# Splitting the RG-LRU branch's scan from its squaring and output gating, and moving the second half of that work later in the layer's step order

A Trainium2 kernel in Tile, reviewed for correctness before it was run.

## The reference

~~~python
import jax, jax.numpy as jnp
from jax import lax
import numpy as np
D_MODEL = 1024
BATCH = 1
SEQ = 512
DEPTH = 2
GROUP_W = D_MODEL // 2
HEAD_DIM = 64
N_HEADS = GROUP_W // HEAD_DIM
D_MIX = 3 * GROUP_W
NORM_EPS = 1e-6
DECAY_LORA = 64
ICL_LORA = 64
RWKV_IN = 3 * GROUP_W + DECAY_LORA + ICL_LORA
GN_EPS = 64e-5
CONV_W = 4
LRU_C = 8.0
Q_LORA = D_MODEL // 4
KV_LORA = D_MODEL // 8
QK_NOPE = 64
QK_ROPE = 32
V_DIM = HEAD_DIM
ROPE_BASE = 10000.0
Q_BLOCK = 128
SPLITS = (RWKV_IN, GROUP_W, GROUP_W, GROUP_W, Q_LORA, KV_LORA, QK_ROPE, GROUP_W)
D_IN = RWKV_IN + GROUP_W + GROUP_W + GROUP_W + Q_LORA + KV_LORA + QK_ROPE + GROUP_W
kernel_name = "hybrid_rwkv7_rglru_mla_heads"
def _split_points(sizes):
    pts, acc = [], 0
    for s in sizes[:-1]:
        acc += s
        pts.append(acc)
    return pts
def rms_norm(x, g, eps=NORM_EPS):
    xf = x.astype(jnp.float32)
    y = xf * lax.rsqrt(jnp.mean(xf * xf, axis=-1, keepdims=True) + eps)
    return (y * g.astype(jnp.float32)).astype(x.dtype)
def token_shift(u):
    return jnp.pad(u[:, :-1], ((0, 0), (1, 0), (0, 0)))
def rwkv7_mix(u, mu, w0, w2, a0, a2, k_k, k_a, r_k, lnx_g, lnx_b):
    B, T, _ = u.shape
    u = u.astype(jnp.float32)
    u = u + mu * (token_shift(u) - u)
    r, k, v, wl, al = jnp.split(u, _split_points((GROUP_W, GROUP_W, GROUP_W, DECAY_LORA, ICL_LORA)), axis=-1)
    log_w = -jax.nn.softplus(-(w0 + jnp.tanh(wl) @ w2)) - 0.5
    decay = jnp.exp(-jnp.exp(log_w))
    a = jax.nn.sigmoid(a0 + al @ a2)
    heads = lambda t: t.reshape(B, T, N_HEADS, HEAD_DIM)
    kk = heads(k * k_k)
    kk = kk / jnp.maximum(jnp.sqrt(jnp.sum(kk * kk, axis=-1, keepdims=True)), 1e-12)
    k = k * (1.0 + (a - 1.0) * k_a)
    r_h, w_h, k_h, v_h, a_h = heads(r), heads(decay), heads(k), heads(v), heads(a)
    b_h = kk * a_h
    def step(S, inp):
        r_t, w_t, k_t, v_t, kk_t, b_t = inp
        sa = jnp.einsum('bhij,bhj->bhi', S, kk_t)
        S = S * w_t[:, :, None, :] - sa[..., None] * b_t[:, :, None, :] + v_t[..., None] * k_t[:, :, None, :]
        return S, jnp.einsum('bhij,bhj->bhi', S, r_t)
    xs = tuple(jnp.swapaxes(t, 0, 1) for t in (r_h, w_h, k_h, v_h, kk, b_h))
    S0 = jnp.zeros((B, N_HEADS, HEAD_DIM, HEAD_DIM), jnp.float32)
    _, y = lax.scan(step, S0, xs)
    y = jnp.swapaxes(y, 0, 1)
    mean = jnp.mean(y, axis=-1, keepdims=True)
    var = jnp.mean(jnp.square(y - mean), axis=-1, keepdims=True)
    y = ((y - mean) * lax.rsqrt(var + GN_EPS)).reshape(B, T, GROUP_W) * lnx_g + lnx_b
    bonus = jnp.sum(r_h * k_h * r_k, axis=-1, keepdims=True) * v_h
    return y + bonus.reshape(B, T, GROUP_W)
def rglru_mix(u, conv_w, conv_b, ga_w, ga_b, gx_w, gx_b, lam):
    B, T, _ = u.shape
    uf = u.astype(jnp.float32)
    up = jnp.pad(uf, ((0, 0), (CONV_W - 1, 0), (0, 0)))
    xc = conv_b + sum(up[:, j:j + T] * conv_w[j] for j in range(CONV_W))
    xb = xc.reshape(B, T, N_HEADS, HEAD_DIM)
    gate_r = jax.nn.sigmoid(jnp.einsum('bthi,hij->bthj', xb, ga_w).reshape(B, T, GROUP_W) + ga_b)
    gate_i = jax.nn.sigmoid(jnp.einsum('bthi,hij->bthj', xb, gx_w).reshape(B, T, GROUP_W) + gx_b)
    log_a = -LRU_C * gate_r * jax.nn.softplus(-lam)
    a = jnp.exp(log_a)
    bx = jnp.sqrt(-jnp.expm1(2.0 * log_a)) * (gate_i * xc)
    def combine(lhs, rhs):
        a_l, b_l = lhs
        a_r, b_r = rhs
        return a_l * a_r, a_r * b_l + b_r
    _, h = lax.associative_scan(combine, (a, bx), axis=1)
    return h
def apply_rope(x, cos, sin):
    half = x.shape[-1] // 2
    x1, x2 = x[..., :half], x[..., half:]
    return jnp.concatenate([x1 * cos - x2 * sin, x1 * sin + x2 * cos], axis=-1)
def mla_mix(q_lat, kv_lat, k_rope, q_norm_g, w_uq, kv_norm_g, w_ukv, cos, sin):
    B, T, _ = q_lat.shape
    q = (rms_norm(q_lat, q_norm_g) @ w_uq).reshape(B, T, N_HEADS, QK_NOPE + QK_ROPE)
    q_nope, q_rope = q[..., :QK_NOPE], q[..., QK_NOPE:]
    kv = (rms_norm(kv_lat, kv_norm_g) @ w_ukv).reshape(B, T, N_HEADS, QK_NOPE + V_DIM)
    k_nope, v = kv[..., :QK_NOPE], kv[..., QK_NOPE:]
    q_rope = apply_rope(q_rope, cos[:, None, :], sin[:, None, :])
    k_rope = apply_rope(k_rope, cos, sin)
    scale = (QK_NOPE + QK_ROPE) ** -0.5
    nb = T // Q_BLOCK
    qn_b = jnp.swapaxes(q_nope.reshape(B, nb, Q_BLOCK, N_HEADS, QK_NOPE), 0, 1)
    qr_b = jnp.swapaxes(q_rope.reshape(B, nb, Q_BLOCK, N_HEADS, QK_ROPE), 0, 1)
    k_pos = jnp.arange(T)
    def block(args):
        qn, qr, start = args
        s = jnp.einsum('bqhd,bkhd->bhqk', qn, k_nope) + jnp.einsum('bqhr,bkr->bhqk', qr, k_rope)
        s = s.astype(jnp.float32) * scale
        q_pos = start + jnp.arange(Q_BLOCK)
        s = jnp.where(k_pos[None, :] <= q_pos[:, None], s, -jnp.inf)
        p = jax.nn.softmax(s, axis=-1).astype(v.dtype)
        return jnp.einsum('bhqk,bkhd->bqhd', p, v)
    o = lax.map(block, (qn_b, qr_b, jnp.arange(nb) * Q_BLOCK))
    return jnp.swapaxes(o, 0, 1).reshape(B, T, GROUP_W)
def setup_inputs(seed: int = 0) -> dict:
    key = jax.random.key(seed)
    ks = jax.random.split(key, 32)
    f32 = jnp.float32
    nrm = lambda k, shape, fan_in: jax.random.normal(k, shape, f32) * (fan_in ** -0.5)
    gain = lambda k, shape: 1.0 + 0.02 * jax.random.normal(k, shape, f32)
    small = lambda k, shape: 0.01 * jax.random.normal(k, shape, f32)
    u_lam = jax.random.uniform(ks[21], (DEPTH, GROUP_W), f32, 0.9, 0.999)
    a_lam = u_lam ** (1.0 / LRU_C)
    return {
        'x': jax.random.normal(ks[0], (BATCH, SEQ, D_MODEL), f32),
        'ln_g': gain(ks[1], (DEPTH, D_MODEL)),
        'w_in': nrm(ks[2], (DEPTH, D_MODEL, D_IN), D_MODEL),
        'rwkv_mu': jax.random.uniform(ks[3], (DEPTH, RWKV_IN), f32),
        'rwkv_w0': jax.random.uniform(ks[4], (DEPTH, GROUP_W), f32, -6.0, 1.0),
        'rwkv_w2': nrm(ks[5], (DEPTH, DECAY_LORA, GROUP_W), DECAY_LORA),
        'rwkv_a0': 0.1 * jax.random.normal(ks[6], (DEPTH, GROUP_W), f32),
        'rwkv_a2': nrm(ks[7], (DEPTH, ICL_LORA, GROUP_W), ICL_LORA),
        'rwkv_k_k': 0.85 + 0.05 * jax.random.normal(ks[8], (DEPTH, GROUP_W), f32),
        'rwkv_k_a': 1.0 + 0.05 * jax.random.normal(ks[9], (DEPTH, GROUP_W), f32),
        'rwkv_r_k': 0.1 * jax.random.normal(ks[10], (DEPTH, N_HEADS, HEAD_DIM), f32),
        'rwkv_lnx_g': gain(ks[11], (DEPTH, GROUP_W)),
        'rwkv_lnx_b': small(ks[12], (DEPTH, GROUP_W)),
        'lru_conv_w': nrm(ks[13], (DEPTH, CONV_W, GROUP_W), CONV_W),
        'lru_conv_b': small(ks[14], (DEPTH, GROUP_W)),
        'lru_ga_w': nrm(ks[15], (DEPTH, N_HEADS, HEAD_DIM, HEAD_DIM), HEAD_DIM),
        'lru_ga_b': small(ks[16], (DEPTH, GROUP_W)),
        'lru_gx_w': nrm(ks[17], (DEPTH, N_HEADS, HEAD_DIM, HEAD_DIM), HEAD_DIM),
        'lru_gx_b': small(ks[18], (DEPTH, GROUP_W)),
        'lru_lam': jnp.log(a_lam) - jnp.log1p(-a_lam),
        'lru_out_g': gain(ks[19], (DEPTH, GROUP_W)),
        'mla_q_norm_g': gain(ks[20], (DEPTH, Q_LORA)),
        'mla_w_uq': nrm(ks[22], (DEPTH, Q_LORA, N_HEADS * (QK_NOPE + QK_ROPE)), Q_LORA),
        'mla_kv_norm_g': gain(ks[23], (DEPTH, KV_LORA)),
        'mla_w_ukv': nrm(ks[24], (DEPTH, KV_LORA, N_HEADS * (QK_NOPE + V_DIM)), KV_LORA),
        'mla_out_g': gain(ks[25], (DEPTH, GROUP_W)),
        'w_out': nrm(ks[26], (DEPTH, D_MIX, D_MODEL), D_MIX),
        'final_g': gain(ks[27], (D_MODEL,)),
    }
def reference(x, ln_g, w_in, rwkv_mu, rwkv_w0, rwkv_w2, rwkv_a0, rwkv_a2, rwkv_k_k, rwkv_k_a, rwkv_r_k,
              rwkv_lnx_g, rwkv_lnx_b, lru_conv_w, lru_conv_b, lru_ga_w, lru_ga_b, lru_gx_w, lru_gx_b, lru_lam,
              lru_out_g, mla_q_norm_g, mla_w_uq, mla_kv_norm_g, mla_w_ukv, mla_out_g, w_out, final_g):
    T = x.shape[1]
    half = QK_ROPE // 2
    inv_freq = ROPE_BASE ** (-jnp.arange(half, dtype=jnp.float32) * 2.0 / QK_ROPE)
    ang = jnp.arange(T, dtype=jnp.float32)[:, None] * inv_freq[None, :]
    cos, sin = jnp.cos(ang), jnp.sin(ang)
    pts = _split_points(SPLITS)
    h = x
    for l in range(DEPTH):
        xn = rms_norm(h, ln_g[l])
        proj = xn @ w_in[l]
        u_a, z_a, u_b, z_b, q_lat, kv_lat, k_rope, z_c = jnp.split(proj, pts, axis=-1)
        y_a = rwkv7_mix(u_a, rwkv_mu[l], rwkv_w0[l], rwkv_w2[l], rwkv_a0[l], rwkv_a2[l], rwkv_k_k[l],
                        rwkv_k_a[l], rwkv_r_k[l], rwkv_lnx_g[l], rwkv_lnx_b[l]).astype(h.dtype)
        y_b = rms_norm(rglru_mix(u_b, lru_conv_w[l], lru_conv_b[l], lru_ga_w[l], lru_ga_b[l], lru_gx_w[l],
                                 lru_gx_b[l], lru_lam[l]), lru_out_g[l]).astype(h.dtype)
        y_c = rms_norm(mla_mix(q_lat, kv_lat, k_rope, mla_q_norm_g[l], mla_w_uq[l], mla_kv_norm_g[l],
                               mla_w_ukv[l], cos, sin), mla_out_g[l]).astype(h.dtype)
        y = jnp.concatenate([y_a * jax.nn.silu(z_a), y_b * jax.nn.silu(z_b), y_c * jax.nn.silu(z_c)], axis=-1)
        h = h + y @ w_out[l]
    return rms_norm(h, final_g)
_drawn_inputs = setup_inputs
def setup_inputs(seed=0):
    import zlib
    import numpy as np
    out = dict(_drawn_inputs(seed))
    spreads = {}
    factors = {'rwkv_a0': 2.811,
     'rwkv_k_k': 3.285,
     'rwkv_lnx_g': 6.437,
     'rwkv_lnx_b': 8.0,
     'lru_ga_b': 8.0,
     'lru_gx_b': 8.0,
     'lru_out_g': 6.324,
     'mla_q_norm_g': 7.491,
     'mla_kv_norm_g': 4.392,
     'mla_out_g': 6.368,
     'final_g': 3.12}
    for name, (base, spread) in spreads.items():
        noise = np.random.default_rng([zlib.crc32(name.encode()), seed]).standard_normal(out[name].shape)
        drawn = base * np.exp(spread * noise) if base else spread * noise
        out[name] = __import__('jax').numpy.asarray(drawn.astype(out[name].dtype))
    for name, factor in factors.items():
        out[name] = (out[name] * factor).astype(out[name].dtype)
    return out
~~~

## The kernel before

This version passed the check below.

Parts that the change does not touch are left out, as marked.

~~~python
from contextlib import ExitStack, nullcontext
import concourse.bass as bass
import concourse.tile as tile
from concourse import mybir
from concourse._compat import with_exitstack
F32 = mybir.dt.float32
F32R = mybir.dt.float32r
BF16 = mybir.dt.bfloat16
I32 = mybir.dt.int32
AF = mybir.ActivationFunctionType
ALU = mybir.AluOpType
AX = mybir.AxisListType
PSUM = bass.MemoryType.PSUM
T = 512
D = 1024
DEPTH = 2
NH = 8
EPS = 1e-6
GN_EPS = 64e-5
LAT = 416
NEG = -1e30
EH = 0.6065306597126334
_VEC = [
    ("mu", 13), ("w0", 4), ("a0", 4), ("k_k", 4), ("k_a", 4), ("r_k", 4), ("lnx_g", 4), ("lnx_b", 4),
    ("cw", 16), ("cb", 4), ("ga_b", 4), ("gx_b", 4), ("lam", 4), ("out_g", 4), ("mla_g", 4), ("qn_g", 2), ("kvn_g", 1), ("ln_g", 8),
]
VO = {}
_o = 0
for _n, _c in _VEC:
    VO[_n] = _o
    _o += _c
NV = _o
_CST = [("ident", 128), ("amask", 128), ("cen", 128)]
CO = {}
_o = 0
for _n, _c in _CST:
    CO[_n] = (_o, _o + _c)
    _o += _c
NCST = _o
@with_exitstack
def body(ctx, tc, x, wc, wl, wo, w2a2, gagx, wuq, wukv, vec, ln_g, fin_g, cst, out, depth=DEPTH):
    nc = tc.nc
    V, A, G = nc.vector, nc.scalar, nc.gpsimd
    P1 = ctx.enter_context(tc.tile_pool(name="p1", bufs=1))
    SB = ctx.enter_context(tc.tile_pool(name="sb", bufs=1))
    PS = ctx.enter_context(tc.tile_pool(name="ps", bufs=1, space=PSUM))
    DR = ctx.enter_context(tc.tile_pool(name="dr", bufs=1, space=bass.MemoryType.DRAM))
    cnt = [0]
    QS, QH = "sssssussussu", "sssus,ssssu,uuu,u sssus,ssssu,uuu,u sssus,ssssu,uuu,u u,uuu,uu,uuuuuuuu"
    BN = (0, 2, 0, 0)
    ORD1 = "M0 L0 L1 C0 M1 C1 P0 L2 O0 M2 U1 O1 C2 U2 P1 L3 M3 C3 U0 P2 O2"
    ORD2 = "G0 U3 G1 P3 G2 Z0 Z1 O3 G3 X0 f4 V0 V1 Z2 Q0 Q1 f0 V2 V3 f1 Q2 Q3 J0 f2 J1 K0 f3 W0 K1 W1 f5 W2 W3"
    ORD3 = "B0 H0 H1 A2 H2 c2 H3 A3 a2 H4 c3 H5 a3 H6 H7 B1 N0 t0 t6 t1 t2 t4 t5 t3 t7 T0 g0 g1 R0 Y0 g2 g3 T1"
    LO = "gi0uw12y3vcm"
    Q1 = "aoooottttaaaooookvvqvkqvkqkqqqqq"
    WA, WB, WC, WD, WE, WF = 1000, 2, 2, 5, 2, 1000
    def tl(tag, shape, dt=F32, bufs=1):
        cnt[0] += 1
        return SB.tile(list(shape), dt, tag=tag, name=f"{tag}_{cnt[0]}", bufs=bufs)
    def g2(shape=(128, 512)):
        return tl("g2", shape, F32, bufs=11)
    def c2(shape=(128, 512), dt=F32):
        return tl("c2", shape, dt, bufs=7)
    def c4(shape, dt=F32):
        return tl("c4", shape, dt, bufs=10)
    def c8(shape):
        return tl("c8", shape, F32, bufs=1)
    def am(shape):
        return tl("am", shape, F32, bufs=2)
    def sm(shape):
        return tl("sm", shape, F32, bufs=24)
    def ps(shape=(128, 512)):
        cnt[0] += 1
        return PS.tile(list(shape), F32, tag="ps", name=f"ps_{cnt[0]}", bufs=2)
    cks = PS.tile([128, 2, 512], F32, tag="ck", name="ck", bufs=1)
    ckn = [0]
    def ck(shape=(128, 512)):
        ckn[0] += 1
        n = 1
        for s in shape[1:]:
            n *= s
        o = cks[:, ckn[0] % 2, 0:n]
        if len(shape) == 3:
            return o.rearrange("p (a b) -> p a b", a=shape[1])
        if len(shape) == 4:
            return o.rearrange("p (a b c) -> p a b c", a=shape[1], b=shape[2])
        return o
    def acc(shape=(128, 512)):
        cnt[0] += 1
        return PS.tile(list(shape), F32, tag="acc", name=f"acc_{cnt[0]}", bufs=4)
    def spill():
        cnt[0] += 1
        return DR.tile([128, 512], F32, name=f"dr_{cnt[0]}")
    last = [None]
    cur = [None]
    SETS = {"S": "sigmoid_and_others", "E": "natural_log_exp_and_others", "Q": "sqrt_and_others"}
    NOSYNC = mybir.DependencyInfo(mybir.DependencyClass.NoSync, mybir.DependencyReason.DATA)
    SYNC = mybir.DependencyInfo(mybir.DependencyClass.Sync, mybir.DependencyReason.DATA)
    def chained(ins):
        ins = getattr(ins, "ins", ins)
        if last[0] is not None:
            tc.add_manual_dep(ins, last[0].name, NOSYNC, reason="table order")
        last[0] = ins
    PE = nc.tensor
    def act(out, in_, func, **kw):
        st = {AF.Sigmoid: "S", AF.Tanh: "S", AF.Sqrt: "Q"}.get(func, "E")
        if cur[0] != st:
            chained(A.preload_act_table_set(SETS[st]))
            cur[0] = st
        chained(A.activation(out=out, in_=in_, func=func, **kw))
    def copy(out, in_, **kw):
        i = A.activation(out=out, in_=in_, func=AF.Copy, **kw)
        return getattr(i, "ins", i)
    C = P1.tile([128, NCST], F32, name="C")
# ... lines 115 to 126 left out
    vecs = P1.tile([128, DEPTH, NV], F32, name="vecs")
    cmk = g2([128, 2, 128])
    raws, gb0, on1 = {}, c4([128, D]), g2([1, 128])
    G.memset(on1, 1.0)
    def raw_weights(j, hf):
        raws[j, hf] = tl("wr", [128, 512], F32, bufs=3)
        return nc.sync.dma_start(out=raws[j, hf], in_=wc[0, j, :, 4 * hf:4 * hf + 4, :].rearrange("p k c -> p (k c)"))
    loads = {
        "i": lambda: nc.scalar.dma_start(out=C[:, 0:128], in_=cst[:, 0:128]),
        "v": lambda: nc.sync.dma_start(out=vecs, in_=vec),
        "c": lambda: nc.sync.dma_start(out=C[:, 128:NCST], in_=cst[:, 128:NCST]),
        "g": lambda: nc.scalar.dma_start(out=gb0[0:1, :], in_=ln_g[0].unsqueeze(0)),
        "m": lambda: nc.sync.dma_start(out=cmk, in_=cst[:, NCST + 1280:NCST + 1536].rearrange("p (a b) -> p a b", a=2)),
        "u": lambda: raw_weights(12, 0),
        "w": lambda: raw_weights(12, 1),
        "y": lambda: raw_weights(0, 0),
    }
    queued = None
    for t in LO:
        with (tc.issue_after(queued) if queued is not None and t not in "gi" else nullcontext()):
            i = x_load(int(t)) if t.isdigit() else loads[t]()
        if t not in "gi":
# ... lines 149 to 152 left out
    bones = P1.tile([128, 128], F32R, name="bones")
    cmask = P1.tile([128, 128], F32, name="cmask")
    ones2 = P1.tile([128, 2], F32, name="ones2")
    G.memset(ones2, 1.0)
    smask = P1.tile([128, 8, 64], F32, name="smask")
    G.memset(smask, 1.0)
    G.memset(smask[:, :, 0:1], 0.0)
    omu = P1.tile([128, DEPTH, 13], F32, name="omu")
# ... lines 161 to 177 left out
    def weights(src, n=512, raw=None):
# ... lines 179 to 181 left out
        H = tl("wH", [128, n], F32R, bufs=4)
        L = tl("wL", [128, n], F32R, bufs=4)
        wn[0] += 1
        i = copy(H, raw)
        if behind:
            tc.add_manual_dep(i, behind.pop(0).name, NOSYNC, reason="issue order")
# ... lines 188 to 193 left out
    def h_half(tt, n):
        if n == 0:
            hss[tt] = sm([128, 2])
        junk = g2()
        A.activation(out=junk, in_=h[tt][:, n * 512:(n + 1) * 512], func=AF.Square, scale=1.0 / 32.0, accum_out=hss[tt][:, n:n + 1])
    def h_rstd(tt):
# ... lines 200 to 210 left out
    sp8 = P1.tile([128, DEPTH, 4], F32, name="sp8")
    nsp8 = P1.tile([128, DEPTH, 4], F32, name="nsp8")
# ... lines 213 to 231 left out
    def norm_gain(l, tt, n):
        hg[tt, n] = g2()
        (G, V)[n].tensor_tensor(out=hg[tt, n], in0=h[tt][:, n * 512:(n + 1) * 512], in1=xn[l][2][:, n * 512:(n + 1) * 512], op=ALU.mult)
    def norm_tile(l, tt):
# ... lines 236 to 238 left out
        for j in range(2):
            p = ps([128, 4, 128])
            if l == 0:
                s = slice(512 * j, 512 * j + 512)
                src = g2()
                scaled[0] = V.scalar_tensor_tensor(out=src, in0=h[tt][:, s], scalar=rs, in1=gb[j], op0=ALU.mult, op1=ALU.mult).ins
            else:
# ... lines 246 to 254 left out
    def keep_warm(o, n):
        w = smask.rearrange("p c s -> p (c s)")
        with tc.issue_after(warmed[0]):
            for _ in range(n):
                i = PE.matmul(o, w[:, 0:128], w[:, 0:256], start=True, stop=True).ins
# ... lines 260 to 262 left out
    def final_tile(tt):
        fin[tt] = rs = h_rstd(tt)
        for t, n in {2: ((2, 1),), 3: ((3, 1), (3, 0), (2, 0))}.get(tt, ((tt, 0), (tt, 1))):
            y = hg[t, n] if (t, n) != (3, 1) else g2()
            if (t, n) == (3, 1):
                V.scalar_tensor_tensor(out=y, in0=h[t][:, 512:1024], scalar=rs, in1=xn[depth][2][:, 512:1024], op0=ALU.mult, op1=ALU.mult)
            elif n:
                V.tensor_scalar(out=y, in0=y, scalar1=rs, scalar2=None, op0=ALU.mult)
            else:
                with tc.issue_after(last[0]):
                    copy(y, y, scale=fin[t])
            (nc.sync, nc.scalar)[n].dma_start(out=ov[:, t, n * 512:(n + 1) * 512], in_=y)
    def one_layer(l):
# ... lines 276 to 281 left out
        def proj(j, halves=False):
            if halves:
                o = acc()
                W = [wfirst.pop((j, hf), None) or weights(wc[l, j, :, 4 * hf:4 * hf + 4, :].rearrange("p k c -> p (k c)"), raw=raws.pop((j, hf), None)) for hf in range(2)]
# ... lines 286 to 296 left out
        def proj_parts(j):
            o = acc()
            def part(hf):
                H, L = weights(wc[l, j, :, 4 * hf:4 * hf + 4, :].rearrange("p k c -> p (k c)"))
                for k in range(4):
                    s = slice(k * 128, (k + 1) * 128)
                    kk = 4 * hf + k
                    mm3(o, (H[:, s], L[:, s]), xk(kk), kk == 0, kk == 7)
            return o, [lambda: part(0), lambda: part(1)]
        def gate_raw(j, o=None):
            o = o or proj(j)
            z = g2()
            copy(z, o)
            return z
        def silu(z):
            s = g2()
            act(s, z, AF.Sigmoid)
            G.tensor_tensor(out=z, in0=z, in1=s, op=ALU.mult)
            return z
        def gate(j, o=None):
            return silu(gate_raw(j, o))
        def token_sums(sq):
            o = ck([128, 8])
            for tt in range(4):
                PE.matmul(o[:, 2 * tt:2 * tt + 2], sq[:, tt * 128:(tt + 1) * 128], ones2, start=True, stop=True)
            return o
        def mix_rstd(s, root=rsqrt):
# ... lines 324 to 330 left out
        def out_steps(m, y):
            W, os = {}, {}
            def step(n, tt, k):
# ... lines 334 to 341 left out
                if k == 3:
# ... lines 343 to 345 left out
                    hsrc[tt, n] = hd
            return [lambda n=n, tt=tt, k=k: step(n, tt, k) for n in range(2) for tt in range(4) for k in range(4)]
        def out_parts(m, y, rs):
            os = {}
            def part(n, k):
                if k == 0:
                    for tt in range(4):
                        os[tt] = (tl("hp", [128, 512], bufs=3) if tt < 3 else c2()), acc()
                        nc.sync.dma_start(out=os[tt][0], in_=hsrc[tt, n])
                W = weights(wo[l, m, n, :, k, :])
# ... lines 356 to 358 left out
                for tt in range(4) if k == 3 else ():
# ... lines 360 to 363 left out
                    hsrc[tt, n] = hd
            return [lambda n=n, k=k: part(n, k) for n in range(2) for k in range(4)]
        def out_proj(m, y, rs, final):
            if final:
# ... lines 368 to 371 left out
            for n in range(2):
# ... lines 373 to 399 left out
                if final and n == 1:
                    W = [weights(wo[l, m, n, :, k, :]) for k in range(4)]
# ... lines 402 to 406 left out
                else:
                    for tt in range(4):
                        start(tt)
                    for k in range(4):
                        W = weights(wo[l, m, n, :, k, :])
# ... lines 412 to 418 left out
        def mixed(j, halves=False):
# ... lines 420 to 422 left out
            copy(pd[:, 1:T + 1], o, scale=vc("mu", j))
            m = g2()
            V.scalar_tensor_tensor(out=m, in0=o, scalar=omu[:, l, j:j + 1], in1=pd[:, 0:T], op0=ALU.mult, op1=ALU.add)
            return m
        w2, wa, wlo = c4([128, 2, T], F32R), c4([128, 2, T], F32R), c4([128, 2, T], F32R)
        lo, hi = slice(0, 64), slice(64, 128)
        for i, rr in enumerate((lo, hi)):
            wf = g2()
            with tc.issue_after(queued):
                nc.sync.dma_start(out=wf, in_=w2a2[l, i])
            copy(w2[:, i, :], wf)
# ... lines 434 to 438 left out
        AM = [am([128, 32, 128]) for _ in range(2)]
        UV = tl("UV", [128, 4, 8, 128])
        PC = tl("PC", [128, 4, 8], bufs=2)
        BT, AR, bonus = [], [], []
        def head_sums(s):
            H, L = c2(dt=F32R), c2(dt=F32R)
# ... lines 445 to 454 left out
        def low_rank(p):
            c = slice(p * 128, (p + 1) * 128)
            for i, (n, rr) in enumerate((("w0", lo), ("a0", hi))):
                o = ps()
                PE.matmul(o, w2[:, i, c], wa[:, i, :], start=True, stop=False)
                PE.matmul(o, wlo[:, i, c], wa[:, i, :], start=False, stop=True)
                s = g2()
                act(s, o, AF.Sigmoid, bias=vc(n, p))
                sig[n, p] = s
        def mixes(p):
            mix[p] = mixed(p, p == 0), mixed(4 + p), mixed(8 + p)
        def chain(p):
            r, k, v = mix[p]
            cl, a = sig["w0", p], sig["a0", p]
            V.tensor_tensor_scan(out=cl, data0=smask.rearrange("p c s -> p (c s)"), data1=cl, initial=0.0, op0=ALU.mult, op1=ALU.add)
            pw = g2([128, 8, 65])
            G.memset(pw[:, :, 0:1], 1.0)
            act(pw[:, :, 1:65], ch8(cl), AF.Exp, scale=-EH)
            Q = cl
            act(Q, cl, AF.Exp, scale=EH)
            sq = c2()
            A.activation(out=sq, in_=k, func=AF.Square, scale=vc("k_k", p))
            o = head_sums(sq)
            V.tensor_scalar(out=sq, in0=o, scalar1=1e-24, scalar2=None, op0=ALU.max)
            y, t = g2(), c2()
            act(y, sq, AF.Ln, scale=65536.0)
            act(y, y, AF.Exp, scale=-0.5)
            V.tensor_tensor(out=t, in0=y, in1=y, op=ALU.mult)
            V.scalar_tensor_tensor(out=t, in0=t, scalar=-32768.0, in1=sq, op0=ALU.mult, op1=ALU.mult)
            V.scalar_tensor_tensor(out=y, in0=t, scalar=1.5, in1=y, op0=ALU.add, op1=ALU.mult)
            kk = y
# ... lines 486 to 545 left out
        inv = {}
        steps = {"L": low_rank, "M": mixes, "C": chain, "O": bonus_term, "P": products, "U": values}
        def run(order):
            for s in order.split():
                steps[s[0]](int(s[1]))
        run(ORD1)
        wmod[0] = WA
        gza = []
        def gate_a(p):
            z = gate(13 + p)
            zd = spill()
            nc.sync.dma_start(out=zd, in_=z)
            gza.append(zd)
        steps["G"] = gate_a
        gz = []
        steps["Z"] = lambda j: gz.append(gate(21 + j))
        yb = []
        stb = {}
        gw = tl("w2", [128, 2, 4, 64])
        with tc.issue_after(queued):
            nc.sync.dma_start(out=gw, in_=gagx[l])
        st, mark = {}, {}
        def lru_in(j, o=None):
            o = o or proj(17 + j)
            ub = g2([128, T + 3])
            G.memset(ub[:, 0:3], 0.0)
            copy(ub[:, 3:], o)
            xc = g2()
            A.activation(out=xc, in_=o, func=AF.Identity, scale=vc("cw", 12 + j), bias=vc("cb", j))
            st[j] = ub, xc
        def lru_conv(j):
            ub, xc = st[j]
            for t in range(3):
                V.scalar_tensor_tensor(out=xc, in0=ub[:, t:t + T], scalar=vc("cw", 4 * t + j), in1=xc, op0=ALU.mult, op1=ALU.add)
        def lru_gates(j):
            xc, gt = st[j][1], []
            for w in range(2):
                o = ps()
                for e in range(2):
                    hr = slice(64 * e, 64 * e + 64)
                    PE.matmul(o[hr, :], gw[hr, w, j, :], xc[hr, :], start=True, stop=True)
                s = g2()
                act(s, o, AF.Sigmoid, bias=vc("gx_b" if w else "ga_b", j))
                gt.append(s)
            G.tensor_tensor(out=gt[1], in0=gt[1], in1=xc, op=ALU.mult)
            th = g2()
            act(th, gt[0], AF.Tanh, scale=sp8[:, l, j:j + 1])
            st[j] = (gt[0], gt[1], th)
        def lru_a(j, o=None):
            lru_in(j, o)
            lru_conv(j)
            lru_gates(j)
        def lru_in_chain(j):
            wmod[0] = WE
            lru_in(j)
        def conv_behind(j):
            with tc.issue_after(mark["V"]):
                lru_conv(j)
        def gates_behind(j):
            with tc.issue_after(mark["P"]):
                lru_gates(j)
        def lru_b_behind(i):
            wmod[0] = WE
            with tc.issue_after(mark["V"]) if i else nullcontext():
                lru_b(2 * i, 2 * i + 1)
        def lru_b(*js):
            for j in js:
                a, bx, th = st[j]
                act(a, a, AF.Exp, scale=nsp8[:, l, j:j + 1])
                a2 = g2()
                A.activation(out=a2, in_=a, func=AF.Square)
                V.scalar_tensor_tensor(out=a2, in0=a2, scalar=1.0, in1=th, op0=ALU.add, op1=ALU.mult)
                V.tensor_scalar(out=a2, in0=a2, scalar1=1.0e-34, scalar2=None, op0=ALU.max)
                st[j] += (a2,)
            for j in js:
                a, bx, th, a2 = st[j]
                act(a2, a2, AF.Sqrt)
                G.tensor_tensor(out=bx, in0=bx, in1=a2, op=ALU.mult)
                hs = th
                V.tensor_tensor_scan(out=hs, data0=a, data1=bx, initial=0.0, op0=ALU.mult, op1=ALU.add)
                sq = a2
                if j == 0:
                    stb[0] = tl("sqn", [128, T])
                    A.activation(out=stb[0], in_=hs, func=AF.Square)
                else:
                    A.activation(out=sq, in_=hs, func=AF.Square)
                    G.tensor_tensor(out=stb[0], in0=stb[0], in1=sq, op=ALU.add)
                V.scalar_tensor_tensor(out=hs, in0=hs, scalar=vc("out_g", j), in1=gz[j], op0=ALU.mult, op1=ALU.mult)
                yb.append(hs)
        def substitute():
            X, X0 = cks.rearrange("p a (t s) -> p (a t) s", s=32), c4([128, 32, 32])
            V.transpose(out=X0.rearrange("p t s -> p (t s)"), in_=inv["D"].rearrange("p t s -> p (t s)"))
            V.tensor_copy(out=X, in_=X0)
            TT = inv["T"] = c8([128, 32, 64])
            for q in (1, 3):
                G.memset(TT[32 * q:32 * q + 32, :, 0:32], 0.0)
            tm = tl("xt", [128, 240])
            for k in range(1, 31):
                n = 31 - k
                tv = tm[:, 0:n * k].rearrange("p (t s) -> p t s", t=n)
                V.tensor_tensor(out=tv, in0=X0[:, k + 1:32, k:k + 1].to_broadcast([128, n, k]),
                                in1=X[:, k:k + 1, 0:k].to_broadcast([128, n, k]), op=ALU.mult)
                V.tensor_tensor(out=X[:, k + 1:32, 0:k], in0=X[:, k + 1:32, 0:k], in1=tv, op=ALU.add)
            V.memset(X.rearrange("p t s -> p (t s)")[:, 0:1024:33], 1.0)
            X1 = inv["X1"] = c4([128, 32, 32])
            V.transpose(out=X1.rearrange("p s y -> p (s y)"), in_=X.rearrange("p t s -> p s t"))
            TD = inv["TD"] = c4([128, 32, 32])
            V.transpose(out=TD.rearrange("p s t -> p t s"), in_=X.rearrange("p t s -> p (t s)"))
            for q in range(4):
                rows = slice(32 * q, 32 * q + 32)
                blk = q % 2
                V.tensor_copy(out=TT[rows, :, blk * 32:(blk + 1) * 32], in_=TD[rows])
            if l == 0:
                decay_rates()
        def corner_left(hf):
            go = ck([128, 16, 32])
            for i in range(16):
                for par in range(2):
                    r0 = slice(64 * par, 64 * par + 32)
                    r1 = slice(64 * par + 32, 64 * par + 64)
                    sy = 16 * hf + i
                    PE.matmul(go[r1, i, :], AM[1 - par][r0, sy, 32:64], inv["X1"][r0, :, sy], start=True, stop=True)
            gs = inv[hf] = c2([128, 16, 32])
            for par in range(2):
                r1 = slice(64 * par + 32, 64 * par + 64)
                copy(gs[r1], go[r1])
        def corner_right(hf):
            xo, TT = ck([128, 16, 32]), inv["T"]
            for i in range(16):
                for par in range(2):
                    r0 = slice(64 * par, 64 * par + 32)
                    r1 = slice(64 * par + 32, 64 * par + 64)
                    PE.matmul(xo[r0, i, :], inv[hf][r1, i, :], TT[r1, 16 * hf + i, 32:64], start=True, stop=True)
            for par in range(2):
                r0 = slice(64 * par, 64 * par + 32)
                copy(TT[r0, 16 * hf:16 * hf + 16, 32:64], xo[r0])
        R0 = {}
        def a_values(p):
            o = ps([128, 8, 64])
            for e in range(2):
                for cp in range(4):
                    for par in range(2):
                        kr_ = slice(64 * par, 64 * par + 64)
                        ur = slice(64 * (1 - par), 64 * (1 - par) + 64)
                        PE.matmul(o[ur, e * 4 + cp, :], AM[par][kr_, p * 8 + e * 4 + cp, 0:64], UV[kr_, p, 2 * cp + par, e * 64:(e + 1) * 64],
                                  start=True, stop=True)
            R0[p] = c2([128, 8, 64])
            copy(R0[p], o)
        def token_major(p):
            o = ps([128, 4, 128])
# ... lines 696 to 700 left out
        def inverses(p):
# ... lines 702 to 710 left out
            for e in range(2):
                for cp in range(4):
                    for par in range(2):
                        ur = slice(64 * (1 - par), 64 * (1 - par) + 64)
                        PE.matmul(o[ur, e * 4 + cp, :], inv["T"][ur, p * 8 + e * 4 + cp, :], R0[p][ur, e * 4 + cp, :], start=True, stop=True)
            for par in range(2):
                (copy if par else V.tensor_copy)(out=ch42(AR[p][:, 0, :], par)[:, 1 - par:4, :], in_=os[par][:, 1 - par:4, :])
# ... lines 718 to 720 left out
        PX = {}
        def fill(n):
# ... lines 723 to 727 left out
            elif n % 2:
                lru_a(n // 2 - 1, o=PX[n // 2][0])
        steps.update({"X": lambda _: substitute(), "J": corner_left, "K": corner_right, "V": a_values, "Q": token_major, "W": inverses, "f": fill})
        yts = []
        vr = tl("vr", [128, 4, 4, 2])
        S = [None] * 8
        def chunk(ch):
            cp, par = ch // 2, ch % 2
            ur = slice(64 * (1 - par), 64 * (1 - par) + 64)
# ... lines 737 to 745 left out
            if ch < 7:
                so = ck([128, 4, 64])
                for p in range(4):
                    for e in range(2):
                        hr = slice(64 * e, 64 * e + 64)
                        hc = slice(e * 64, (e + 1) * 64)
                        mark["P"] = PE.matmul(so[hr, p, :], BT[p][:, ch, hc], UV[:, p, ch, hc], start=True, stop=True).ins
                sn = S[ch + 1] = tl("S", [128, 4, 64], bufs=3)
                pc = PC[:, :, ch:ch + 1].to_broadcast([128, 4, 64])
                if ch:
                    V.tensor_tensor(out=so, in0=so, in1=S[ch], op=ALU.add)
                mark["V"] = V.tensor_tensor(out=sn, in0=so, in1=pc, op=ALU.mult).ins
            if par == 0:
                return
            yt = c2([128, 4, 2, 64])
            sq = c2([128, 4, 2, 64])
            yo = [ps([128, 4, 64]) for _ in range(2)]
            for p in range(4):
# ... lines 764 to 773 left out
            for e in range(2):
                V.tensor_copy(out=yt[:, :, e, :], in_=yo[e])
                A.activation(out=sq[:, :, e, :], in_=yo[e], func=AF.Square)
            V.tensor_reduce(out=vr[:, cp, :, :], in_=sq, axis=AX.X, op=ALU.add)
            yts.append(yt)
        def group_norm():
            V.tensor_scalar(out=vr, in0=vr, scalar1=1.0 / 64.0, scalar2=GN_EPS, op0=ALU.mult, op1=ALU.add)
            rs = rsqrt(vr, [128, 4, 4, 2], "vr2")
            for cp in range(4):
                V.tensor_tensor(out=yts[cp], in0=yts[cp], in1=rs[:, cp].unsqueeze(3).to_broadcast([128, 4, 2, 64]), op=ALU.mult)
        lat, ln_t, gzc = {}, {}, []
        misc = {}
        def lat_products(kk):
            wmod[0] = WC
            if kk == 0:
                lat.update((tt, acc([128, LAT])) for tt in range(4))
                ktab = misc["k"] = tl("xt", [128, 2, 4, 32])
                nc.sync.dma_start(out=ktab, in_=cst[:, NCST + 1024:NCST + 1280].rearrange("p (e n c) -> p e n c", e=2, n=4))
            W = weights(wl[l, :, kk, :], LAT)
            for tt in range(4):
                c = slice(tt * 128, (tt + 1) * 128)
                mm3(lat[tt], (xH[:, kk, c], xL[:, kk, c]), W, kk == 0, kk == 7)
        def latents(part):
            if part == 0:
                for tt in range(4):
                    ln_t[tt] = g2([128, 448])
                    mark["T"] = copy(ln_t[tt][:, 0:LAT], lat[tt])
                return
            kcos, ksin = misc["k"][:, 0], misc["k"][:, 1]
            lst = sm([128, 4, 2])
            for tt in range(4):
                j1, q = g2([128, 256]), ln_t[tt]
                A.activation(out=j1, in_=q[:, 0:256], func=AF.Square, scale=1.0 / 16.0, accum_out=lst[:, tt, 0:1])
                A.activation(out=j1[:, 0:128], in_=q[:, 256:384], func=AF.Square, scale=1.0 / 8.0, accum_out=lst[:, tt, 1:2])
            ms = sm([128, 4, 2])
            V.tensor_scalar(out=ms[:, :, 0:1], in0=lst[:, :, 0:1], scalar1=EPS, scalar2=None, op0=ALU.add)
            V.tensor_scalar(out=ms[:, :, 1:2], in0=lst[:, :, 1:2], scalar1=0.5, scalar2=EPS, op0=ALU.mult, op1=ALU.add)
            rl = rsqrt(ms, [128, 4, 2])
            for tt in range(4):
                q = ln_t[tt]
                copy(q[:, 0:256], q[:, 0:256], scale=rl[:, tt, 0:1])
                copy(q[:, 256:384], q[:, 256:384], scale=rl[:, tt, 1:2])
                a, b = tl("ro", [128, 32], bufs=4), tl("ro", [128, 32], bufs=4)
                V.tensor_tensor(out=a, in0=q[:, 384:416], in1=kcos[:, tt, :], op=ALU.mult)
                for d in range(2):
                    V.tensor_tensor(out=b[:, 16 * d:16 * d + 16], in0=q[:, 400 - 16 * d:416 - 16 * d], in1=ksin[:, tt, 16 * d:16 * d + 16], op=ALU.mult)
                for d in range(2):
                    V.tensor_tensor(out=q[:, 384 + 32 * d:416 + 32 * d], in0=a, in1=b, op=ALU.add)
        def gate_c(p):
            wmod[0] = WF if p < 2 else WC
            gzc.append(gate(25 + p))
        def b_sums(_):
            misc["rsb"] = mix_rstd(token_sums(stb[0]))
        def b_split(_):
            with tc.issue_after(mark["T"]):
                yb[:] = [ysplit(y) for y in yb]
        steps.update({"H": chunk, "N": lambda _: group_norm(), "A": lru_in_chain, "c": conv_behind, "a": gates_behind, "B": lru_b_behind, "R": b_sums, "Y": b_split,
                      "t": lat_products, "T": latents, "g": gate_c})
        run(ORD2)
        run(ORD3)
        rsb = misc["rsb"]
        qtab = c4([128, 2, T])
        nc.sync.dma_start(out=qtab, in_=cst[:, NCST:NCST + 1024].rearrange("p (e t) -> p e t", e=2))
        latT = {}
        def lat_step(s):
            p = ps()
            if s == 3:
                for tt in range(4):
                    PE.transpose(p[0:64, tt * 128:(tt + 1) * 128], ln_t[tt][:, 384:448], ident)
                latT[3] = p
                return
            for tt in range(4):
                PE.transpose(p[:, tt * 128:(tt + 1) * 128], ln_t[tt][:, s * 128:(s + 1) * 128], ident)
            H, L = (lambda t: (t[:, 0, :], t[:, 1, :]))(c4([128, 2, T], F32R))
            gv = vc("qn_g", s) if s < 2 else vc("kvn_g", 0)
            copy(H, p, scale=gv)
            V.scalar_tensor_tensor(out=L, in0=p, scalar=gv, in1=f(H), op0=ALU.mult, op1=ALU.subtract)
            latT[s] = H, L
        ya = []
        def ya_step(p):
            bo, zz = g2(), g2()
            nc.sync.dma_start(out=bo, in_=bonus[p])
            nc.sync.dma_start(out=zz, in_=gza[p])
            o = ps()
            for cp in range(4):
                PE.transpose(o[:, cp * 128:(cp + 1) * 128], yts[cp][:, p, :, :].rearrange("p a b -> p (a b)"), ident)
            V.scalar_tensor_tensor(out=bo, in0=o, scalar=vc("lnx_g", p), in1=bo, op0=ALU.mult, op1=ALU.add)
            V.tensor_tensor(out=zz, in0=zz, in1=bo, op=ALU.mult)
            ya.append(ysplit(zz, G))
        op1 = out_parts(1, yb, rsb)
        WW = {}
        seqs = {"t": [lambda s=s: lat_step(s) for s in range(4)], "a": [lambda p=p: ya_step(p) for p in range(4)], "o": op1}
        K2 = am([128, 4, 2, T])
        def key_step(p):
            if p == 0:
                WW["k"] = weights(wukv[l, :, 0:512])
            WK, kr = WW["k"], latT[3]
            o = acc()
            s = slice(p * 128, (p + 1) * 128)
            mm3(o, (WK[0][:, s], WK[1][:, s]), latT[2], True, True)
            copy(K2[0:64, p, 0, :], o[0:64, :])
            copy(K2[64:128, p, 1, :], o[64:128, :])
            if p == 0:
                copy(K2[64:128, 0, 0, :], kr[0:64, :])
                copy(K2[0:64, 0, 1, :], kr[0:64, :])
            else:
                copy(K2[64:128, p, 0, :], K2[64:128, 0, 0, :])
                copy(K2[0:64, p, 1, :], K2[0:64, 0, 1, :])
        uvt = tl("UV", [128, 2, 2048])
        Vt = uvt[:, 0, :].rearrange("p (t h i) -> p t h i", t=4, h=8)
        PT = uvt[:, 1, :].rearrange("p (k t) -> p k t", k=4)
        def value_step(tt):
            if tt == 0:
                WW["v"] = weights(wukv[l, :, 512:1024])
            WV = WW["v"]
# ... lines 889 to 893 left out
        def query_step(h):
# ... lines 895 to 897 left out
            WQ = WW["q"]
# ... lines 899 to 903 left out
        for n, fn, c in (("k", key_step, 4), ("v", value_step, 4), ("q", query_step, 8)):
            seqs[n] = [lambda fn=fn, i=i: fn(i) for i in range(c)]
        wmod[0] = WF
        for s in Q1:
# ... lines 908 to 911 left out
        def score_steps(p):
            if p % 2:
                big = c8([128, 4, T])
                pb = [c2()] + [big[:, i, :] for i in range(4)]
            else:
                pb = [c2() for _ in range(5)]
            P = {}
            for e in range(2):
# ... lines 920 to 923 left out
            def step(e, qt):
# ... lines 925 to 934 left out
                V.tensor_scalar(out=pm[:, 0:n], in0=pm[:, 0:n], scalar1=rc, scalar2=None, op0=ALU.mult)
            return [lambda e=e, qt=qt: step(e, qt) for qt in range(4) for e in range(2)]
        def heads(p, fill):
            ot = ck()
            for kt in range(4):
# ... lines 940 to 948 left out
                for k2 in (kt - 1, kt):
                    for e in range(2):
                        i = PE.matmul(ot[e * 64:(e + 1) * 64, k2 * 128:T], Vt[:, k2, 2 * p + e, :], PT[:, 2 * (k2 % 2) + e, 0:(4 - k2) * 128],
                                      start=(k2 == 0), stop=(k2 == 3))
                        if k2 < kt and e == 0:
                            tc.add_manual_dep(i.ins, last_pt.name, SYNC, reason="one group")
            if p == 0:
                A.activation(out=stc, in_=ot, func=AF.Square)
            else:
                sq = g2()
                A.activation(out=sq, in_=ot, func=AF.Square)
                G.tensor_tensor(out=stc, in0=stc, in1=sq, op=ALU.add)
            y = g2()
            V.scalar_tensor_tensor(out=y, in0=ot, scalar=vc("mla_g", p), in1=gzc[p], op0=ALU.mult, op1=ALU.mult)
            yc.append(y)
# ... lines 964 to 972 left out
        for p, s in enumerate(QH.split(" ")):
            emit("s" * len(ahead))
            if p < 3:
                ahead += score_steps(p + 1)
            heads(p, [lambda t=t: emit(t) for t in s.split(",")])
        emit("u" * 32)
        wmod[0] = WC
        out_proj(2, [ysplit(y) for y in yc], lambda: mix_rstd(token_sums(stc), rsqrt_ln), True)
    go, wk = [ck(), ck()], acc([128, 256])
    for n in range(2):
# ... lines 983 to 985 left out
    for tt in range(4):
# ... lines 987 to 991 left out
        if tt == 0:
            behind += [last[0]] * 2
            with tc.issue_after(scaled[0]):
                wfirst.update({(12, hf): weights(None, raw=raws.pop((12, hf))) for hf in range(2)})
        behind += [hc[tt]] * BN[tt]
        if tt == 3:
            with tc.issue_after(getattr(last_v, "ins", last_v)):
                V.tensor_scalar(out=omu, in0=vecs[:, :, 0:13], scalar1=-1.0, scalar2=1.0, op0=ALU.mult, op1=ALU.add)
                V.tensor_copy(out=bones, in_=cmk[:, 1, :])
# ... lines 1001 to 1003 left out
def _constants():
# ... lines 1005 to 1015 left out
    cos, sin = np.cos(ang).astype(f32), np.sin(ang).astype(f32)
    c2, s2 = np.concatenate([cos, cos], 1), np.concatenate([-sin, sin], 1)
    sc = f32(96.0 ** -0.5)
    qt = np.empty((128, 2, T), f32)
    qt[0:64, 0] = sc
    qt[64:96, 0] = c2.T * sc
    qt[96:128, 0] = s2.T * sc
    qt[64:128, 1] = sc
    qt[0:32, 1] = c2.T * sc
    qt[32:64, 1] = s2.T * sc
    kc = c2.reshape(4, 128, 32).transpose(1, 0, 2).reshape(128, 128)
    ks = s2.reshape(4, 128, 32).transpose(1, 0, 2).reshape(128, 128)
    parts = {"ident": ident, "amask": amask, "cen": ident - bones / f32(64.0)}
    return np.ascontiguousarray(np.concatenate([parts[n] for n, _ in _CST] + [qt.reshape(128, 1024), kc, ks, cmask, bones], axis=1))
def _layout(i):
# ... lines 1031 to 1033 left out
    L = DEPTH
# ... lines 1035 to 1066 left out
_ORDER = ["x", "wc", "wl", "wo", "w2a2", "gagx", "wuq", "wukv", "vec", "ln_g", "fin_g", "cst"]
def kernel(**inputs):
# ... lines 1069 to 1076 left out
    for name in _ORDER:
        a = lay[name]
        arrays[f"in_{name}_dram"] = a
        args.append(nc.dram_tensor(f"in_{name}_dram", a.shape, _mybir.dt.from_np(a.dtype), kind="ExternalInput").ap())
    args.append(nc.dram_tensor("out_0_dram", (T, D), F32, kind="ExternalOutput").ap())
    with _tile.TileContext(nc) as tc:
        body(tc, *args)
    r = _run(nc, [arrays], core_ids=[0])
    return r.results[0]["out_0_dram"].reshape(1, T, D)
~~~

## The change

The RG-LRU tail is divided in two: `lru_b` keeps the decay, square root and scan, and a new `lru_c` takes the squares for the norm, their sum and the multiplication by `out_g` and the gate. Heads 0 and 1 still run both parts together at `B0`. For heads 2 and 3 the second part becomes step `C1`, placed after `T0` and queued on ScalarE behind the latent copies with `tc.issue_after(mark["T"])`. ScalarE can then evacuate the latent accumulators without first doing the squares, which nothing needs until `R0` and `Y0`.

~~~diff
--- before.py
+++ after.py
@@ -49,9 +49,9 @@
     QS, QH = "sssssussussu", "sssus,ssssu,uuu,u sssus,ssssu,uuu,u sssus,ssssu,uuu,u u,uuu,uu,uuuuuuuu"
     BN = (0, 2, 0, 0)
     ORD1 = "M0 L0 L1 C0 M1 C1 P0 L2 O0 M2 U1 O1 C2 U2 P1 L3 M3 C3 U0 P2 O2"
     ORD2 = "G0 U3 G1 P3 G2 Z0 Z1 O3 G3 X0 f4 V0 V1 Z2 Q0 Q1 f0 V2 V3 f1 Q2 Q3 J0 f2 J1 K0 f3 W0 K1 W1 f5 W2 W3"
-    ORD3 = "B0 H0 H1 A2 H2 c2 H3 A3 a2 H4 c3 H5 a3 H6 H7 B1 N0 t0 t6 t1 t2 t4 t5 t3 t7 T0 g0 g1 R0 Y0 g2 g3 T1"
+    ORD3 = "B0 H0 H1 A2 H2 c2 H3 A3 a2 H4 c3 H5 a3 H6 H7 B1 N0 t0 t6 t1 t2 t4 t5 t3 t7 T0 C1 g0 g1 R0 Y0 g2 g3 T1"
     LO = "gi0uw12y3vcm"
     Q1 = "aoooottttaaaooookvvqvkqvkqkqqqqq"
     WA, WB, WC, WD, WE, WF = 1000, 2, 2, 5, 2, 1000
     def tl(tag, shape, dt=F32, bufs=1):
@@ -607,8 +607,13 @@
         def lru_b_behind(i):
             wmod[0] = WE
             with tc.issue_after(mark["V"]) if i else nullcontext():
                 lru_b(2 * i, 2 * i + 1)
+            if i == 0:
+                lru_c(0, 1)
+        def lru_c_behind(_):
+            with tc.issue_after(mark["T"]):
+                lru_c(2, 3)
         def lru_b(*js):
             for j in js:
                 a, bx, th = st[j]
                 act(a, a, AF.Exp, scale=nsp8[:, l, j:j + 1])
@@ -622,9 +627,11 @@
                 act(a2, a2, AF.Sqrt)
                 G.tensor_tensor(out=bx, in0=bx, in1=a2, op=ALU.mult)
                 hs = th
                 V.tensor_tensor_scan(out=hs, data0=a, data1=bx, initial=0.0, op0=ALU.mult, op1=ALU.add)
-                sq = a2
+        def lru_c(*js):
+            for j in js:
+                hs, sq = st[j][2:]
                 if j == 0:
                     stb[0] = tl("sqn", [128, T])
                     A.activation(out=stb[0], in_=hs, func=AF.Square)
                 else:
@@ -826,9 +833,9 @@
             misc["rsb"] = mix_rstd(token_sums(stb[0]))
         def b_split(_):
             with tc.issue_after(mark["T"]):
                 yb[:] = [ysplit(y) for y in yb]
-        steps.update({"H": chunk, "N": lambda _: group_norm(), "A": lru_in_chain, "c": conv_behind, "a": gates_behind, "B": lru_b_behind, "R": b_sums, "Y": b_split,
+        steps.update({"H": chunk, "N": lambda _: group_norm(), "A": lru_in_chain, "c": conv_behind, "a": gates_behind, "B": lru_b_behind, "C": lru_c_behind, "R": b_sums, "Y": b_split,
                       "t": lat_products, "T": latents, "g": gate_c})
         run(ORD2)
         run(ORD3)
         rsb = misc["rsb"]
~~~

## The check

The check is the build for the chip, then a run in the instruction-level simulator with its race detector on. The run must end, and the outputs must be finite and agree with the reference within bounds. The ways it can end:

A. it passes
B. a data race: two accesses to the same memory (SBUF, PSUM or DRAM) that nothing orders, a PSUM bank conflict among them
C. a semaphore race: a wait that different increments can meet, or an increment or clear that is not ordered with a wait and can change what the wait sees
D. deadlock or hang: instructions wait on each other for ever, whether the build finds the cycle, the simulator stops, or the run times out
E. NaN or inf turns up in an output or on the way
F. wrong values: finite, but they differ from the reference by more than the check allows
G. a read of memory that was never written or still holds another tile's data, or an access out of bounds
H. the build refuses the kernel: no space, an operand or instruction that the hardware rules do not allow, or a check of the builder such as low-precision accumulation
I. the chip stops the program with an error

## The review, before the run

**Step table.** `C` already named `chain`, used by `ORD1`. `run(ORD1)` executes before `steps.update(...)`, `ORD2` has no `C`, and the table is rebuilt in each `one_layer`. In `ORD3`, `C1` reaches `lru_c_behind`. Safe.

**Handles.** `lru_b` ends with `st[j] = (a, bx, th, a2)`, so `hs, sq = st[j][2:]` yields `th` and `a2`. `mark["T"]` is set in `latents(0)` at `T0`, just before `C1`. `stb[0]` is created for j = 0 at `B0`. `yb` is appended in order 0, 1, 2, 3 and is complete before `Y0`; `R0` also follows `C1`. Safe.

**Values and races.** The arithmetic is the same. Square reads `hs` before the VectorE op overwrites it, and Tile tracks that hazard. There is no new PSUM use and no manual semaphore.

**ScalarE tables.** Square goes through `A.activation`, outside the `act` chain, as before. Safe.

**B0 slots.** Four `gz`, six tiles of `st[0]` and `st[1]`, and two `a2` make 12 for `g2`'s 11 slots. Nothing sticks: the second `a2`'s Square is unchained, so `sqrt(a2_0)`, the multiply and scan 0 can run first and free `a` and `bx` of head 0. The old version had the same pressure.

**T0 slots: the place that deserves the least trust.** `g2` has `bufs=11`, and every tile takes a whole slot whatever its shape. Live tiles when `T0` starts, after `B1`:

- `hs` for heads 0 to 3 holds 4. They are the `th` tiles kept in `yb`, read by `ysplit` at `Y0`, which is itself under `tc.issue_after(mark["T"])`.
- `a2` for heads 2 and 3 holds 2. The Square in `lru_c` writes `sq`, which is this tile, and the GpSimd add reads it, so its release waits for `C1`.
- `gz[2]` and `gz[3]` hold 2. Their last reader is the `scalar_tensor_tensor` in `lru_c`. It overwrites `hs`, so it must follow the Square that reads `hs`.

That is 8. `latents(0)` then asks for four more with `ln_t[tt] = g2([128, 448])`, making 12 against 11.

The first three copies fill slots 9, 10 and 11. The fourth copy, into `ln_t[3]`, needs a release. The loop overwrites `mark["T"]` on every trip, so its final value is exactly that fourth copy.

Every release that could help lies behind it. The Squares for heads 2 and 3 are ScalarE instructions traced inside `tc.issue_after(mark["T"])`, so each has an edge to the `ln_t[3]` copy. The gating ops wait for those Squares. The `ysplit` copies wait for the same mark. The copy waits for a slot, and the slot waits for the copy.

Reordering cannot break this, because the edge is explicit and tiles of one tag are first written in code order. The `ln_t` tiles themselves are read later, in `lat_step`.

In the old version `B1` also ran the squares and gating, with its VectorE work tied to `mark["V"]` and its ScalarE work not tied to `mark["T"]`. `a2` and `gz` were therefore free by `T0`: 4 + 4 = 8 of 11.

**Remaining doubt.** The bodies of `ysplit` and `fill` are not shown. If `gz[3]` were not a `g2` tile, or `ysplit` released `hs` of heads 0 and 1 without ScalarE, the count would fall to 11 or below. `gate(j, o)` returns a `g2` tile, and wrapping `b_split` in a ScalarE ordering edge makes sense only if `ysplit` copies on ScalarE. Both exceptions look unlikely.

The scheduler would find this cycle while building layer 0, before any simulation.

Chances: A 9%, B 1%, C 1%, D 84%, E 0.5%, F 1.5%, G 1%, H 1.5%, I 0.5%.

Forecast: D

## The result

The version deadlocked.

~~~text
DeadlockException: Deadlock detected!
Tile hp_604_3322 (needed by I-3324, InstDMACopy from kernel.py::354) is waiting for a slot of tag 'hp' of pool 'sb' (bufs=3); all of that tag's slots are held by hp_561_3155, hp_563_3158, hp_565_3161.
Tile g2_493_2863 (needed by I-2864, InstActivation from kernel.py::112) is waiting for a slot of tag 'g2' of pool 'sb' (bufs=11); all of that tag's slots are held by g2_354_1739, g2_369_1834, g2_388_2013, g2_400_2156, g2_440_2498, g2_451_2597, g2_457_2673, g2_458_2678, g2_490_2857, g2_491_2859, g2_492_2861.
Tile acc_528_3029 (needed by I-3036, InstMatmult from kernel.py::191) is waiting for a slot of tag 'acc' of pool 'ps' (bufs=4); all of that tag's slots are held by acc_464_2710, acc_494_2871, acc_503_2914, acc_519_2987.
Tile wH_576_3205 (needed by I-3207, InstActivation from kernel.py::112) is waiting for a slot of tag 'wH' of pool 'sb' (bufs=4); all of that tag's slots are held by wH_530_3032, wH_533_3050, wH_570_3169, wH_573_3187.
Tile wr_615_3352 (needed by I-3353, InstDMACopy from kernel.py::181) is waiting for a slot of tag 'wr' of pool 'sb' (bufs=3); all of that tag's slots are held by wr_575_3203, wr_578_3221, wr_612_3334.
If the tiles on a line above must be live at the same time, raise bufs= for their tag or give some of them another tag.
  line 1089, in kernel: with _tile.TileContext(nc) as tc:
~~~

## The repair

A later version passed the same check. Against the failing version:

~~~diff
--- before.py
+++ after.py
@@ -624,23 +624,24 @@
                 st[j] += (a2,)
             for j in js:
                 a, bx, th, a2 = st[j]
                 act(a2, a2, AF.Sqrt)
                 G.tensor_tensor(out=bx, in0=bx, in1=a2, op=ALU.mult)
                 hs = th
                 V.tensor_tensor_scan(out=hs, data0=a, data1=bx, initial=0.0, op0=ALU.mult, op1=ALU.add)
         def lru_c(*js):
             for j in js:
-                hs, sq = st[j][2:]
+                hs = st[j][2]
                 if j == 0:
                     stb[0] = tl("sqn", [128, T])
                     A.activation(out=stb[0], in_=hs, func=AF.Square)
                 else:
+                    sq = g2()
                     A.activation(out=sq, in_=hs, func=AF.Square)
                     G.tensor_tensor(out=stb[0], in0=stb[0], in1=sq, op=ALU.add)
                 V.scalar_tensor_tensor(out=hs, in0=hs, scalar=vc("out_g", j), in1=gz[j], op0=ALU.mult, op1=ALU.mult)
                 yb.append(hs)
         def substitute():
             X, X0 = cks.rearrange("p a (t s) -> p (a t) s", s=32), c4([128, 32, 32])
             V.transpose(out=X0.rearrange("p t s -> p (t s)"), in_=inv["D"].rearrange("p t s -> p (t s)"))
             V.tensor_copy(out=X, in_=X0)
             TT = inv["T"] = c8([128, 32, 64])
~~~

## Which parts matter

Each of these was run through the same check:

- only the part of the repair at lines 638 to 638 (from `A.activation(out=sq, in_=hs, func=AF.Square)`) of the failing version: passed the check

## Why

The fault is a slot cycle in tag `g2`, which has `bufs=11`. It arises where `T0` meets the new step `C1`.

The waiter comes before the releasing instructions in code order. At `T0`, `latents(0)` runs `ln_t[tt] = g2([128, 448])` and `mark["T"] = copy(ln_t[tt][:, 0:LAT], lat[tt])` four times. `mark["T"]` ends as the fourth copy.

The slots it needs are held by tiles allocated earlier whose last use is traced later. After `B1` these are:

- four `hs` tiles (the `th` tiles; `yb` holds those of heads 0 and 1 already and gets those of heads 2 and 3 at `C1`), used again by `ysplit` at `Y0`, under `tc.issue_after(mark["T"])`;
- `a2` of heads 2 and 3, because `hs, sq = st[j][2:]` makes `sq` that tile, so the Square at `C1` writes it and the GpSimd add reads it;
- `gz[2]` and `gz[3]`, last read by the `scalar_tensor_tensor` in `lru_c`, which overwrites `hs` and so follows the Square.

That makes 8. Three `ln_t` tiles bring it to 11, and the fourth finds no slot.

The Squares for heads 2 and 3 are ScalarE instructions inside `with tc.issue_after(mark["T"])`, so each carries an edge to that fourth copy. The copy waits for a slot, the slots wait for the Squares, and the Squares wait for the copy.

The message has this shape. `g2_493_2863`, needed by an InstActivation, waits. Three of the eleven holders, `g2_490_2857`, `g2_491_2859` and `g2_492_2861`, come directly before it in number, as the first three `ln_t` tiles would. Eight are older. The adjacent pair `g2_457_2673` and `g2_458_2678` fits the two `a2` tiles of `B1`. The message does not name variables, so this mapping is inferred from order and count.

The other four lines fit as consequences. The waiting tiles on them have higher numbers, so they come later in the code. `acc_464_2710` is older than the stuck copy and fits a `lat` accumulator not yet evacuated. The `hp`, `wH` and `wr` waits belong to later projections and weight loads. The message does not prove that none of them is an independent cycle, but the repair leaves those tags alone and passes.

In the version before, `B1` also did the squares and gating, so `a2` and `gz` of heads 2 and 3 were free by `T0`. The demand there was 4 + 4 = 8.

The repair gives the Square a fresh tile: `sq = g2()` in the `else` branch. The last use of `a2` is then the GpSimd multiply `G.tensor_tensor(out=bx, in0=bx, in1=a2, op=ALU.mult)` in `lru_b`, which does not wait for `mark["T"]`. At `T0` the older tiles are four `hs` and two `gz`, so 6 + 4 = 10 of 11. The new `sq` of head 2 takes the eleventh slot. Head 3's `sq` can take a slot that head 2's add or gating releases.

The run of the part inserted before `A.activation(out=sq, in_=hs, func=AF.Square)` passed by itself, so `sq = g2()` decides. Changing `hs, sq = st[j][2:]` to `hs = st[j][2]` only drops a name that is overwritten in the `else` branch and unused for `j == 0`. This is a cure: the lifetime that closed the cycle is gone, and the late placement of `C1` remains. The margin is one slot at `T0`.

Whether `bufs=12` for `g2`, or dropping the `issue_after` in `lru_c_behind`, would also pass is not run. The bodies of `ysplit` and `fill` are left out, so the eight older holders cannot all be named with certainty.

## On a chip

The build stops with an exception when the `TileContext` closes, so no program reaches a chip and no wrong result could come from it. The objection is not an artefact of the simulator: the schedule has no valid order with 11 slots and this edge. This rests on the tool message and the code.

## The review in hindsight

The review was right, and the deciding step was the count at `T0`: 4 `hs`, 2 `a2` and 2 `gz` live, plus four `ln_t` tiles, "making 12 against 11". It tied that count to the fact that the final `mark["T"]` is the very copy that lacks a slot. The message shows the same split: eight older holders, three consecutive recent ones, and a fourth tile waiting.

It also saw that `sq` is the `a2` tile and that its release therefore moves to `C1`, which is the lifetime the repair removes. It listed `a2`, `gz` and `hs` side by side and did not say which was cheapest to free; the partial run shows that freeing the two `a2` tiles is enough.

Its doubt about `ysplit` and `fill` was fair, since both bodies are left out. The message lists four more waiting tags that the review did not foresee, but they sit later in the code and need no separate cause.

## What to carry to other kernels

When a step is moved later, recount the slots of each tag at every allocation it now passes, and include scratch tiles that the moved code reuses, since the reuse stretches their lifetime as well. When the moved code is also ordered behind a marked instruction, check whether that instruction's own output needs a slot that only the moved code can release. A fresh scratch tile can cost fewer slots than reusing an old one: here it took the demand at `T0` from 12 to 10 against 11, and the run with only that line passed.
